# A change to a kernel

A Trainium2 kernel in Tile. Each change is traced through the code before it is run; then its result is given, and at the end why.

## The inputs

From the reference program:

~~~python
D_MODEL = 2048
BATCH = 1
SEQ = 256
DEPTH = 1
D_MIX = D_MODEL
ATTN_WIDTH = D_MIX // 2
HGRN_WIDTH = D_MIX - ATTN_WIDTH
ATTN_HEAD_DIM = 128
N_ATTN_HEADS = ATTN_WIDTH // ATTN_HEAD_DIM
HGRN_HEAD_DIM = 128
N_HGRN_HEADS = HGRN_WIDTH // HGRN_HEAD_DIM
IN_COLS = 3 * ATTN_WIDTH + 4 * HGRN_WIDTH
MOBA_BLOCK = 256
MOBA_TOPK = 3
MOBA_Q_BLOCK = 64
HGRN_CHUNK = 64
N_GROUPS = 4
EXPERTS_PER_GROUP = 4
N_EXPERTS = N_GROUPS * EXPERTS_PER_GROUP
TOPK_IN_GROUP = 2
D_EXPERT = D_MODEL // 2
RMS_EPS = 1e-6
kernel_name = "hymba_moba_hgrn2_hmoe_block"
_drawn_inputs = setup_inputs
def setup_inputs(seed: int = 0) -> dict:
    key = jax.random.key(seed)
    ks = jax.random.split(key, 16)
    f32 = jnp.float32
    def nrm(k, shape, scale):
        return jax.random.normal(k, shape, f32) * scale
    return {
        "x": nrm(ks[0], (BATCH, SEQ, D_MODEL), 1.0),
        "norm_mix_g": 1.0 + nrm(ks[1], (DEPTH, D_MODEL), 0.02),
        "w_in": nrm(ks[2], (DEPTH, D_MODEL, IN_COLS), D_MODEL ** -0.5),
        "hgrn_lb_logits": nrm(ks[3], (DEPTH + 1, HGRN_WIDTH), 0.5),
        "hgrn_out_norm_g": 1.0 + nrm(ks[4], (DEPTH, HGRN_HEAD_DIM), 0.02),
        "w_out": nrm(ks[5], (DEPTH, D_MIX, D_MODEL), D_MIX ** -0.5),
        "norm_ffn_g": 1.0 + nrm(ks[6], (DEPTH, D_MODEL), 0.02),
        "w_group_router": nrm(ks[7], (DEPTH, D_MODEL, N_GROUPS), D_MODEL ** -0.5),
        "b_group_router": nrm(ks[8], (DEPTH, N_GROUPS), 0.01),
        "w_expert_router": nrm(ks[9], (DEPTH, N_GROUPS, D_MODEL, EXPERTS_PER_GROUP), D_MODEL ** -0.5),
        "b_expert_router": nrm(ks[10], (DEPTH, N_GROUPS, EXPERTS_PER_GROUP), 0.01),
        "w_gate": nrm(ks[11], (DEPTH, N_EXPERTS, D_MODEL, D_EXPERT), D_MODEL ** -0.5),
        "w_up": nrm(ks[12], (DEPTH, N_EXPERTS, D_MODEL, D_EXPERT), D_MODEL ** -0.5),
        "w_down": nrm(ks[13], (DEPTH, N_EXPERTS, D_EXPERT, D_MODEL), D_EXPERT ** -0.5),
        "final_norm_g": 1.0 + nrm(ks[14], (D_MODEL,), 0.02),
    }
def setup_inputs(seed=0):
    import zlib
    import numpy as np
    out = dict(_drawn_inputs(seed))
    spreads = {}
    factors = {'hgrn_out_norm_g': 3.393,
     'b_group_router': 6.41,
     'b_expert_router': 21.365,
     'final_norm_g': 7.759,
     'norm_ffn_g': 4.038}
    for name, (base, spread) in spreads.items():
        noise = np.random.default_rng([zlib.crc32(name.encode()), seed]).standard_normal(out[name].shape)
        drawn = base * np.exp(spread * noise) if base else spread * noise
        out[name] = __import__('jax').numpy.asarray(drawn.astype(out[name].dtype))
    for name, factor in factors.items():
        out[name] = (out[name] * factor).astype(out[name].dtype)
    return out
~~~

## The kernel

This version passes the check below. Parts that the changes do not touch are left out, as marked.

~~~python
from collections import deque
from contextlib import ExitStack, nullcontext
import concourse.bass as bass
import concourse.tile as tile
from concourse import mybir
from concourse.bass import ds
from concourse._compat import with_exitstack
F32 = mybir.dt.float32
F32R = mybir.dt.float32r
BF16 = mybir.dt.bfloat16
I32 = mybir.dt.int32
U8 = mybir.dt.uint8
AF = mybir.ActivationFunctionType
ALU = mybir.AluOpType
AX = mybir.AxisListType
PSUM = bass.MemoryType.PSUM
P = 128
T = 256
NT = 2
D = 2048
NC = D // P
H = 8
DH = 128
NG = 4
NE = 16
DE = 1024
CAP = 64
EPS = 1e-6
SCALE = DH ** -0.5
FAR = 1000.0
LEVELS = (1, 2, 4, 8, 16, 32, 64)
# ... lines 32 to 39 left out
):
    nc = tc.nc
    mm = nc.tensor.matmul
    V = nc.vector
    S = nc.scalar
    cst = ctx.enter_context(tc.tile_pool(name="cst", bufs=1, side="left"))
    xpool = ctx.enter_context(tc.tile_pool(name="xpool", bufs=1, side="left"))
    cm = tc.alloc_tile_pool(name="cm", bufs=1, side="right")
    arena = ctx.enter_context(tc.tile_pool(name="arena", bufs=1, side="left"))
    pm = tc.alloc_tile_pool(name="pm", bufs=1, space=PSUM)
    def single(s, shape, dtype=F32, name="ar"):
        return arena.tile(shape, dtype, name=name, tag=f"s{s}")
    def double(d, shape, dtype=F32, name="ar"):
        return arena.tile(shape, dtype, name=name, tag=f"d{d}")
    shared = {k: double(k, [P, 2, 2048], name=f"sh{k}") for k in (1, 2, 3, 8)}
    def half(s):
        if s == 0:
            return single(0, [P, 2048], name="sg")
        return shared[s[0]][:, s[1]]
    def pair(s):
        t = half(s).rearrange("p (a b) -> p a b", a=2)
        return t[:, 0], t[:, 1]
    def pbig():
        return pm.tile([P, 1024], F32, name="pp", tag="pp", bufs=2)
    def psmall():
        return pm.tile([P, 512], F32, name="pw", tag="pw", bufs=3)
# ... lines 66 to 79 left out
    lastraw = None
    def issue_raw(i, hs=None):
        nonlocal lastraw
        if i < len(wseq):
            src, c, k, col = wseq[i]
            w = 2048 // k
            raw = half((8, i % 2)).rearrange("p (k w) -> p k w", k=k)
            for h in hs or ((0, k),):
                lastraw = nc.sync.dma_start(
                    out=raw[:, h[0]:h[1]], in_=src[:, c + h[0]:c + h[1], col:col + w]).ins
            raws[i] = raw
    X = xpool.tile([P, NT, D], F32, name="X")
    xv = x[0].rearrange("(n p) d -> p n d", p=P)
    grow = cm.tile([16, P], F32, name="grow")
    S.dma_start(out=grow, in_=norm_mix_g.rearrange("o (c p) -> (o c) p", p=P))
    rows = cm.tile([32, P], F32, name="rows")
    frow = cst.tile([16, P], F32, name="frow")
    def load_x(a, b):
        nc.sync.dma_start(out=X[:, :, a:b], in_=xv[:, :, a:b])
# ... lines 99 to 102 left out
    def more_raw(a, b):
        nc.sync.dma_start(out=first_raw[:, a:b], in_=src0[:, c0_ + a:c0_ + b, col0_:col0_ + 512])
# ... lines 105 to 111 left out
    S.dma_start(out=rows[0:16], in_=norm_ffn_g.rearrange("o (c p) -> (o c) p", p=P))
    S.dma_start(out=rows[16:32], in_=hgrn_lb_logits.rearrange("a (h p) -> (a h) p", p=P))
    S.dma_start(out=frow, in_=final_norm_g.rearrange("(c p) -> c p", p=P))
    gfe = cst.tile([P, NC], F32, name="gfe")
    ident = cst.tile([P, P], F32, name="ident")
# ... lines 117 to 119 left out
    ones_f = cm.tile([P, 1], F32, name="ones_f")
    nc.gpsimd.memset(ones_f, 1.0)
    masks = {}
    for m in LEVELS[:5]:
        nb = 64 // m
        mf = cm.tile([P, nb, m], F32, name="mf", tag="mf", bufs=2)
# ... lines 126 to 130 left out
        mk = cm.tile([P, nb, m], U8, name=f"mask{m}")
        nc.gpsimd.tensor_copy(mk, mf)
        masks[m] = mk
    dist0 = cm.tile([P, P], F32, name="dist0")
    dist1 = cm.tile([P, T], F32, name="dist1")
# ... lines 136 to 141 left out
    slot = cst.tile([P, P], F32, name="slot")
    nc.gpsimd.iota(slot.rearrange("p (a s) -> p a s", a=2), pattern=[[0, 2], [1, CAP]],
                   base=-int(FAR), channel_multiplier=0, allow_small_or_imprecise_dtypes=True)
    before = cst.tile([P, P], BF16, name="before")
# ... lines 146 to 148 left out
    ones = cst.tile([P, P], BF16, name="ones")
    nc.gpsimd.memset(ones, 1.0)
    fold = cst.tile([P, 20], F32, name="fold")
# ... lines 152 to 155 left out
    trif = cst.tile([P, 4, 4], F32, name="trif")
# ... lines 157 to 159 left out
    tri = cst.tile([P, 4, 4], U8, name="tri")
    nc.gpsimd.tensor_copy(tri, trif)
    ssq = cst.tile([P, NT, 5], F32, name="ssq")
    small8 = cst.tile([P, 8], F32, name="small8")
    rf = small8[:, 0:2]
    nc.gpsimd.memset(rf, 1.0)
    rin = cm.tile([P, NT], F32, name="rin")
    def rstd(dst, src, width):
        V.tensor_scalar(dst, src, 1.0 / width, EPS, ALU.mult, ALU.add)
        V.reciprocal(dst, dst)
        S.activation(dst, dst, AF.Sqrt)
# ... lines 171 to 175 left out
    cols = cst.tile([P, 48], F32, name="cols")
    gmix = cols[:, 0:16]
    gffn = cols[:, 16:32]
    def columns(dst, src, k):
        pc = psmall()
        nc.tensor.transpose(pc[:, :k], src, ident[:k, :k])
        return V.tensor_copy(dst, pc[:, :k])
    wps = psmall()
    def warm(k):
        for i in range(k):
            tc.keep_in_program_order(mm(wps[:, 0:P], ident, ident, start=True, stop=True))
# ... lines 187 to 190 left out
    def step(k=1):
        while k and bgq:
            try:
                next(bgq[0])
                k -= 1
            except StopIteration:
                bgq.popleft()
    def drain():
        while bgq:
            step()
# ... lines 201 to 205 left out
    NEARLY = len(early_loads)
# ... lines 207 to 209 left out
    def source(idx, a, b):
        e, kind, i = pieces[idx]
        if kind < 2:
            return (w_gate, w_up)[kind][0, e].rearrange("(b p q) f -> p b q f", p=P, q=4)[
                :, i, a:b, :]
        return w_down[0, e].rearrange("(z p j) d -> p z j d", p=P, j=4)[
            :, i // 2, i % 2 * 2 + a:i % 2 * 2 + b, :]
# ... lines 217 to 248 left out
    def units():
# ... lines 250 to 253 left out
        for hf in range(2):
# ... lines 255 to 275 left out
            yield t[:, 0], t[:, 1]
    def proj_t(hook=None):
        pp = pbig()
        def put(*a, **kw):
            r = mm(*a, **kw)
            if hook:
                tc.keep_in_program_order(r)
# ... lines 283 to 303 left out
    def proj_n(aTh, aTl, c0=0, c1=NC, w=512):
        pp = pbig().rearrange("p (n f) -> p n f", n=2)[:, :, 0:w]
        c = c0
        while c < c1:
            for hi, lo in units():
# ... lines 309 to 316 left out
                step(4 if w == 256 else 2 if c0 else 1)
        return pp
    def h_chunks(c):
        pt = psmall().rearrange("p (k t) -> p k t", k=2)
        for k in range(2):
            for n in range(NT):
                tr = nc.tensor.transpose(pt[:, k, n * P:(n + 1) * P],
                                         X[:, n, (c + k) * P:(c + k + 1) * P], ident)
                tc.keep_in_program_order(tr)
        for k in range(2):
            dh, dl = hTh[c // 8][:, c % 8 + k], hTl[c // 8][:, c % 8 + k]
            h_last[0] = S.activation(dh, pt[:, k], AF.Copy, scale=gmix[:, c + k:c + k + 1]).ins
            hl = V.scalar_tensor_tensor(dl, pt[:, k], gmix[:, c + k:c + k + 1], dh.bitcast(F32),
                                        ALU.mult, ALU.subtract).ins
        h_made[c // 2] = h_last[0], hl
    rd = cm.tile([P, 2, T], F32, name="rd")
    rB = rd[:, 0]
    dg = rd[:, 1].rearrange("p (n t) -> p n t", n=NT)
    lb = cm.tile([P, H], F32, name="lb")
    lbc = cm.tile([P, H], F32, name="lbc")
    gno = cm.tile([P, DH], F32, name="gno")
    bias = cst.tile([P, 20], F32, name="bias")
    wr = cm.tile([P, NC, 32], F32, name="wr")
    nc.gpsimd.memset(wr, 0.0)
    gfr = cm.tile([P, NC], F32, name="gfr")
    def early():
        for i in range(4):
            for n in range(NT):
                with tc.issue_after(h_last[0]):
                    jk = cst.tile([P, 512], BF16, name="jk", tag="jk", bufs=1)
                    S.activation(jk, X[:, n, i * 512:(i + 1) * 512], AF.Square,
                                 accum_out=ssq[:, n, i:i + 1])
        V.tensor_reduce(rin, ssq[:, :, 0:4], AX.X, ALU.add)
        rstd(rin, rin, D)
        yield
        for n in range(NT):
            V.tensor_scalar(dg[:, n], ident, rin[:, n:n + 1], None, ALU.mult)
        pr_ = psmall()
        mm(pr_[:, :T], ones_f.to_broadcast([P, P]), dg.rearrange("p n t -> p (n t)"), start=True, stop=True)
        V.tensor_copy(rB, pr_[:, :T])
        yield
        columns(cols[:, 16:48], rows, 32)
        lbm = cm.tile([P, H], F32, name="lbm")
        lbe = cm.tile([P, 2, H], F32, name="lbe")
# ... lines 361 to 363 left out
        S.activation(lbe, lbe, AF.Exp)
        V.tensor_tensor(lbm, lbe[:, 0], lbe[:, 1], ALU.add)
        V.reciprocal(lbm, lbm)
        V.tensor_tensor(lb, lbe[:, 0], lbm, ALU.mult)
        V.tensor_scalar(lbc, lb, -1.0, 1.0, ALU.mult, ALU.add)
        yield
    small = deque()
    def later_load(dst, src):
        small.append(lambda: nc.sync.dma_start(out=dst, in_=src))
    later_load(gno, hgrn_out_norm_g[0:1, :].to_broadcast([P, DH]))
    later_load(gfe.rearrange("p (b q) -> p b q", q=4),
# ... lines 375 to 386 left out
    def hgrn(f, k, q, AT, sc, later):
        for h2 in range(2):
            pa = psmall().rearrange("p (a t) -> p a t", a=4)
            for a in range(4):
                h, n = 2 * h2 + a // 2, a % 2
                ts = slice(n * P, (n + 1) * P)
                mm(pa[:, a], k[:, h, ts], q[:, h, ts], start=True, stop=True)
            V.tensor_tensor(AT[:, 2 * h2:2 * h2 + 2].rearrange("p h n t -> p (h n) t"), pa,
                            ident.unsqueeze(1).to_broadcast([P, 4, P]), ALU.mult)
        V.tensor_tensor(q, q, f, ALU.mult)
        yield
        G = f
        go = 0
        for m in LEVELS:
            pa = psmall().rearrange("p (a j) -> p a j", a=8)
            for h in range(4):
                for n in range(NT):
                    ts = slice(n * P, (n + 1) * P)
                    if m < 32:
                        mm(pa[:, 2 * h + n], k[:, h, ts],
                           q[:, h, ts].rearrange("p (b z m) -> p b z m", z=2, m=m)[:, :, 1],
                           start=True, stop=True)
                    else:
                        for s in range(0, P, 2 * m):
                            c = n * P + s
                            mm(pa[s:s + m, 2 * h + n, 0:m], k[:, h, c:c + m],
                               q[:, h, c + m:c + 2 * m], start=True, stop=True)
            nbt = T // (2 * m)
            Gp = G.rearrange("p h (b z) -> p (h b) z", z=2)
# ... lines 416 to 421 left out
            if m < 64:
# ... lines 423 to 426 left out
                G = G2
            if m < 32:
                V.copy_predicated(
                    AT.rearrange("p h n (b z m) -> p (h n) b z m", z=2, m=m)[:, :, :, 1],
                    masks[m].unsqueeze(1).to_broadcast([P, 8, 64 // m, m]),
                    pa.rearrange("p a (b m) -> p a b m", m=m))
            else:
                for s in range(0, P, 2 * m):
                    V.tensor_copy(AT.rearrange("p h n t -> p (h n) t")[s:s + m, :, s + m:s + 2 * m],
# ... lines 436 to 439 left out
        for h in range(4):
            mm(pa[:, h], k[:, h, 0:P], q[:, h, P:T], start=True, stop=True)
        S.activation(off, pa, AF.Copy)
        yield
        while "vv" not in later:
# ... lines 445 to 447 left out
        os_ = cm.tile([P, NT, 4], F32, name="os", tag="os", bufs=2)
        for n in range(NT):
            po = psmall().rearrange("p (h e) -> p h e", h=4)
            for h in range(4):
                hs = slice(h * DH, (h + 1) * DH)
                mm(po[:, h], AT[:, h, n], vv[:, n, hs], start=True, stop=n == 0)
                if n == 1:
                    mm(po[:, h], off[:, h], vv[:, 0, hs], start=False, stop=True)
            S.activation(o[:, n], po, AF.Copy)
            for h in range(4):
                jk = cm.tile([P, DH], BF16, name="jko", tag="jko", bufs=2)
                S.activation(jk, po[:, h], AF.Square, accum_out=os_[:, n, h:h + 1])
            yield
        rstd(os_, os_, DH)
        for n in range(NT):
            for h in range(4):
# ... lines 464 to 467 left out
    def gate_out(g, sg, later):
# ... lines 469 to 471 left out
        for h2 in range(2):
            pt = psmall().rearrange("p (h t) -> p h t", h=2)
            for k in range(2):
                for n in range(NT):
                    nc.tensor.transpose(pt[:, k, n * P:(n + 1) * P], og[:, n, 2 * h2 + k], ident)
            cs = slice(4 * g + 2 * h2, 4 * g + 2 * h2 + 2)
            S.activation(oTh[1][:, cs], pt, AF.Copy)
            V.tensor_tensor(oTl[1][:, cs], pt, oTh[1][:, cs].bitcast(F32), ALU.subtract)
            yield
    def attention(g, qT, kT, s1, sc, later):
# ... lines 482 to 484 left out
        for h in range(4):
            mm(pa[:, h], qT[:, h, 0:P], kT[:, h, 0:P], start=True, stop=True)
        for h in range(4):
            V.scalar_tensor_tensor(s0[:, h], dist0, slopes[h], pa[:, h], ALU.mult, ALU.add)
        yield
        for h2 in range(2):
            pa = psmall().rearrange("p (h t) -> p h t", h=2)
            for k in range(2):
                h = 2 * h2 + k
                mm(pa[:, k], qT[:, h, P:T], kT[:, h], start=True, stop=True)
            for k in range(2):
                h = 2 * h2 + k
                V.scalar_tensor_tensor(s1[:, h], dist1, slopes[h], pa[:, k], ALU.mult, ALU.add)
            yield
        mx = cm.tile([P, 8], F32, name="mx", tag="mx", bufs=2)
        sm = cm.tile([P, 8], F32, name="sm", tag="sm", bufs=2)
        V.tensor_reduce(mx[:, 0:4], s0, AX.X, ALU.max)
        V.tensor_reduce(mx[:, 4:8], s1, AX.X, ALU.max)
        V.tensor_scalar(mx, mx, -SCALE, None, ALU.mult)
        for n, s in ((0, s0), (1, s1)):
            for h in range(4):
                i = 4 * n + h
                S.activation(s[:, h], s[:, h], AF.Exp, bias=mx[:, i:i + 1], scale=SCALE,
                             accum_out=sm[:, i:i + 1])
        yield
        V.reciprocal(sm, sm)
        for n, s in ((0, s0), (1, s1)):
            for h in range(4):
                i = 4 * n + h
                V.tensor_scalar(s[:, h], s[:, h], sm[:, i:i + 1], None, ALU.mult)
        yield
        while "vA" not in later:
            yield
        vA = later["vA"]
        for h2 in range(2):
            po = psmall().rearrange("p (h t) -> p h t", h=2)
            for k in range(2):
                h = 2 * h2 + k
                pT = sc[:, 512 + 384 * h:896 + 384 * h].rearrange("p (b t) -> p b t", b=3)
                pa = psmall().rearrange("p (b t) -> p b t", b=4)
                nc.tensor.transpose(pa[:, 0], s0[:, h], ident)
                nc.tensor.transpose(pa[:, 1], s1[:, h, 0:P], ident)
                nc.tensor.transpose(pa[:, 2], s1[:, h, P:T], ident)
                S.activation(pT, pa[:, 0:3], AF.Copy)
                yield
                hs = slice(h * DH, (h + 1) * DH)
                mm(po[:, k], vA[:, 0, hs], pT[:, 0:2].rearrange("p b t -> p (b t)"),
                   start=k == 0, stop=False, skip_group_check=True)
                mm(po[:, k, P:T], vA[:, 1, hs], pT[:, 2], start=False, stop=k == 1,
                   skip_group_check=True)
            cs = slice(4 * g + 2 * h2, 4 * g + 2 * h2 + 2)
            S.activation(oTh[0][:, cs], po, AF.Copy)
            V.tensor_tensor(oTl[0][:, cs], po, oTh[0][:, cs].bitcast(F32), ALU.subtract)
            yield
    def heads(t):
        return t.rearrange("p (h t) -> p h t", h=4)
    def tiles(t):
        return t.rearrange("p (n f) -> p n f", n=NT)
    def att_block(g, a, hook=None):
        later = {}
        kT, qT = map(heads, pair(a[0]))
# ... lines 546 to 553 left out
        V.tensor_tensor(qT, ps, rBh, ALU.mult)
        bgq.append(attention(g, qT, kT, s1, half(a[2]), later))
        ps = proj_n(hTh, hTl)
        for n in range(NT):
            S.activation(vA[:, n], ps[:, n], AF.Copy, scale=rin[:, n:n + 1])
        later["vA"] = vA
    def rec_block(g, a):
# ... lines 561 to 565 left out
        for h in range(4):
            hh = 4 * g + h
            V.tensor_scalar(f[:, h], f[:, h], lbc[:, hh:hh + 1], lb[:, hh:hh + 1],
                            ALU.mult, ALU.add)
        V.tensor_scalar(k, f, -1.0, 1.0, ALU.mult, ALU.add)
        ps = proj_t()
        q, qs = map(heads, pair(a[1]))
# ... lines 573 to 576 left out
        AT = AT.rearrange("p (h n t) -> p h n t", h=4, n=NT)
        vv = tiles(vv)
        o, sg = pair(a[3])
        later["o_"] = o.rearrange("p (n h e) -> p n h e", n=NT, h=4)
        bgq.append(hgrn(f, k, q, AT, half(a[4]), later))
        ps = proj_n(hTh, hTl)
        for n in range(NT):
            S.activation(vv[:, n], ps[:, n], AF.Copy, scale=rin[:, n:n + 1])
        later["vv"] = vv
        ps = proj_n(hTh, hTl)
        sg = tiles(sg)
        for n in range(NT):
            S.activation(sg[:, n], ps[:, n], AF.Sigmoid, scale=rin[:, n:n + 1])
            V.scalar_tensor_tensor(sg[:, n], ps[:, n], rin[:, n:n + 1], sg[:, n],
                                   ALU.mult, ALU.mult)
# ... lines 592 to 597 left out
    pl = pm.tile([64, T], F32, name="pl")
    x2 = X
    def mmo(*a, **k):
        tc.keep_in_program_order(mm(*a, **k))
    def transpose(dst, src):
        tc.keep_in_program_order(nc.tensor.transpose(dst, src, ident))
    plt = [None]
    sq4 = small8[:, 4:6]
    def out_block(b, col, w, pp, last):
        bs = slice(col, col + w)
        for n in range(NT):
            V.tensor_tensor(x2[:, n, bs], x2[:, n, bs], pp[:, n], ALU.add)
            if last:
                jk = cst.tile([P, 512], BF16, name="jk", tag="jk", bufs=1)
                S.activation(jk[:, 0:w], x2[:, n, bs], AF.Square, accum_out=ssq[:, n, b:b + 1])
        yield
        if not last:
            return
        k = w // P
        for j in range(0, k, 2):
            xT = xTs[xi[0] % 2]
            xi[0] += 1
            xj = x2[:, :, bs].rearrange("p n (q j) -> p n j q", j=k)
            if b == 4:
                for n in range(NT):
# ... lines 623 to 626 left out
                for n in range(NT):
                    for i in range(2):
                        mmo(plt[0][:, n], xT[:, i, n * P:(n + 1) * P],
                            wr[:, col // P + j + i, 0:20], start=False, stop=i == 1,
                            skip_group_check=True)
                return
            pt = psmall().rearrange("p (j t) -> p j t", j=2)
            for i in range(2):
                for n in range(NT):
                    nc.tensor.transpose(pt[:, i, n * P:(n + 1) * P], xj[:, n, j + i], ident)
            V.tensor_copy(xT, pt)
            yield
# ... lines 639 to 642 left out
        if b == 3:
            V.tensor_reduce(sq4, ssq[:, :, 0:4], AX.X, ALU.add)
            V.tensor_scalar(sq4, sq4, EPS * D, None, ALU.add)
            lt = dist1[0:64]
            V.tensor_copy(lt, pl)
            plt[0] = psmall()[:, :40].rearrange("p (n e) -> p n e", n=NT)
            for n in range(NT):
                mm(plt[0][:, n], lt[:, n * P:(n + 1) * P], fold[0:64], start=n == 0, stop=False,
                   skip_group_check=True)
            yield
    xTs = [cm.tile([P, 2, T], F32, name="xT"), rd]
    xi = [0]
    for hf, blocks in ((0, half0), (1, half1)):
        for b, (col, w) in enumerate(blocks):
            pp = proj_n(oTh, oTl, 8 * hf, 8 * hf + 8, w)
            bgq.append(out_block(b, col, w, pp, hf == 1))
        if hf == 0:
            tc.keep_in_program_order(S.activation(rf[:, 0:1], rf[:, 0:1], AF.Sqrt))
    drain()
    while nxt < NEARLY:
        load()
    busy = pbig()
    def keep_busy(k, ps, lhs, rhs):
        for i in range(k):
            mmo(ps[0:lhs.shape[1], 0:P], lhs, rhs, start=True, stop=True)
    keep_busy(3, busy, ident, ident)
    r2 = small8[:, 2:4]
    V.tensor_tensor(r2, sq4, ssq[:, :, 4], ALU.add)
    V.reciprocal(r2, r2)
    S.activation(r2, r2, AF.Sqrt, scale=float(D))
    Z = cst.tile([P, 5, NT, 4], F32, name="Z")
    for n in range(NT):
        V.scalar_tensor_tensor(Z[:, :, n], plt[0][:, n].rearrange("p (g e) -> p g e", g=5),
                               r2[:, n:n + 1], bias.rearrange("p (g e) -> p g e", g=5),
                               ALU.mult, ALU.add)
    Zf = Z.rearrange("p g n e -> p (g n) e")
    ma = cst.tile([P, 10], F32, name="ma")
    vm = cst.tile([P, 10], F32, name="vm")
    tmp = cst.tile([P, 10, 4], F32, name="tmp")
    rank = cst.tile([P, 10, 4], F32, name="rank")
    M2 = cst.tile([P, 8, 4], F32, name="M2")
    E2 = cst.tile([P, 8, 4], F32, name="E2")
    G1 = cst.tile([P, 8], F32, name="G1")
    G1n = G1.rearrange("p (g n) -> p n g", n=NT)
    keep_busy(6, busy, Z.rearrange("p g n e -> p (g n e)"), ident)
    wins = dist1[:, 0:160].rearrange("p (a b c) -> p a b c", a=10, b=4)
    ties = xTs[0].rearrange("p j t -> p (j t)")[:, 0:160].rearrange("p (a b c) -> p a b c", a=10, b=4)
# ... lines 690 to 692 left out
    V.copy_predicated(wins, tri.unsqueeze(1).to_broadcast([P, 10, 4, 4]), ties)
    V.tensor_reduce(rank, wins, AX.X, ALU.add)
    V.tensor_scalar(G1n, rank[:, 8:10], 0.0, None, ALU.is_equal)
    gm = G1.rearrange("p (g n) -> p g n", n=NT).unsqueeze(3).to_broadcast([P, 4, NT, 4])
    selb = cst.tile([P, 4, NT, 4], BF16, name="selb")
    V.scalar_tensor_tensor(selb.rearrange("p g n e -> p (g n) e"), rank[:, 0:8], 2.0,
                           G1.unsqueeze(2).to_broadcast([P, 8, 4]), ALU.is_lt, ALU.mult)
    pr = psmall()[:, :48].rearrange("p (a g e) -> p a g e", a=3, g=4)
    mmo(pr[:, 0], before, selb[:, :, 0], start=True, stop=True)
    mmo(pr[:, 1], ones, selb[:, :, 0], start=True, stop=False)
    mmo(pr[:, 1], before, selb[:, :, 1], start=False, stop=True)
    mmo(pr[:, 2], ones, selb[:, :, 0], start=True, stop=False)
    mmo(pr[:, 2], ones, selb[:, :, 1], start=False, stop=True)
    keep_busy(3, busy, ident, ident)
    rk = cst.tile([P, NT, 4, 4], F32, name="rk")
    for n in range(NT):
        V.scalar_tensor_tensor(rk[:, n], selb[:, :, n], -FAR, pr[:, n], ALU.mult, ALU.add)
    rk4 = rk
    rk = rk.rearrange("p n g e -> p n (g e)")
    cmax = cst.tile([P, 1], F32, name="cmax")
    gs = small8[:, 4:6]
    fac = cst.tile([P, 8], F32, name="fac")
    comb = cst.tile([P, 4, NT, 4], F32, name="comb")
    over = cst.tile([P, NT, 4, 4], F32, name="over")
    cmaxi = cst.tile([1, 1], I32, name="cmaxi")
    def cmax_of_ranks():
        with tc.issue_after(pg_last[0]):
            V.tensor_reduce(cmax, prc, AX.X, ALU.max)
            V.tensor_copy(cmaxi, cmax[:1])
    def weights_of_routes():
        V.tensor_reduce(ma, Zf, AX.X, ALU.max)
        V.tensor_scalar(M2, rank[:, 0:8], 2.0, None, ALU.is_lt)
        V.tensor_tensor(Zf, Zf, ma.unsqueeze(2).to_broadcast([P, 10, 4]), ALU.subtract)
        S.activation(Zf, Zf, AF.Exp)
        V.tensor_tensor(E2, Zf[:, 0:8], M2, ALU.mult)
        V.tensor_reduce(fac, E2, AX.X, ALU.add)
        V.reciprocal(fac, fac)
        V.tensor_reduce(gs, Zf[:, 8:10], AX.X, ALU.add)
        V.reciprocal(gs, gs)
        V.tensor_tensor(tmp[:, 8:10], Zf[:, 8:10], G1n, ALU.mult)
        V.tensor_reduce(vm[:, 8:10], tmp[:, 8:10], AX.X, ALU.max)
        V.tensor_tensor(gs, gs, vm[:, 8:10], ALU.mult)
        facv = fac.rearrange("p (g n) -> p g n", g=4)
# ... lines 736 to 741 left out
    prc = tmp.rearrange("p a e -> p (a e)")[:, 0:16]
    S.activation(prc, pr[:, 2].rearrange("p g e -> p (g e)"), AF.Copy)
    cm.release()
    pm.release()
    mp = tc.alloc_tile_pool(name="mp", bufs=1, side="right")
    pq = tc.alloc_tile_pool(name="pq", bufs=1, space=PSUM)
    def advance():
        if nxt < len(loads):
            load()
    def piece(e, kind, i):
        return loaded.pop((e * 3 + kind) * 4 + i)
    def pscr():
        return pq.tile([P, 512], F32, name="pt", tag="pt", bufs=2)
    def ptwo(name):
        return pq.tile([P, 2, 512], F32, name=name, tag="two", bufs=2)
    pg_last = [None]
    xg_made = []
    def gather_matrix(e):
        pg = mp.tile([P, NT, CAP], F32, name="pg")
        for n in range(NT):
            pg_last[0] = V.tensor_scalar(pg[:, n], slot[:, :CAP], rk[:, n, e:e + 1],
                                         r2[:, n:n + 1], ALU.is_equal, ALU.mult).ins
        return pg
    def gather(pg):
        xn = mp.tile([P, 2, 512], F32, name="xn")
        for j in range(2):
            ps = pscr()
            for n in range(NT):
                for z in range(2):
                    b = 2 * j + z
                    mmo(ps[64 * z:64 * z + 64], pg[:, n], x2[:, n, b * 512:(b + 1) * 512],
                        start=n == 0, stop=n == 1)
            S.activation(xn[:, j], ps, AF.Copy)
        return xn
    def turn(xn):
        xg = mp.tile([P, NC, CAP], F32, name="xg")
        for j in range(2):
            pt = pscr().rearrange("p (q z s) -> p q z s", q=4, z=2)
            xq = xn[:, j].rearrange("s (p q) -> s q p", q=4)
            for q in range(4):
                transpose(pt[:, q].rearrange("p z s -> p (z s)"), xq[:, q])
            for z in range(2):
                c0 = (2 * j + z) * 4
                V.tensor_tensor(xg[:, c0:c0 + 4], pt[:, :, z],
                                gfe[:, c0:c0 + 4].unsqueeze(2).to_broadcast([P, 4, CAP]),
                                ALU.mult)
        return xg
    def gather_turned(xg, pg, b, q0, q1, pt):
        xb = x2[:, :, b * 512:(b + 1) * 512].rearrange("t n (p q) -> t n q p", q=4)
        for q in range(q0, q1):
            for n in range(NT):
                mmo(pt[:, q], xb[:, n, q], pg[:, n], start=n == 0, stop=n == 1)
        if q1 == 4:
            xg_made.append(V.tensor_tensor(
                xg[:, 4 * b:4 * b + 4], pt,
                gfe[:, 4 * b:4 * b + 4].unsqueeze(2).to_broadcast([P, 4, CAP]), ALU.mult).ins)
    def scatter_matrix(e):
        pcm = mp.tile([P, NT, P], F32, name="pcm")
        for n in range(NT):
            V.tensor_scalar(pcm[:, n], slot, rk[:, n, e:e + 1], comb[:, e // 4, n, e % 4:e % 4 + 1],
                            ALU.is_equal, ALU.mult)
        pt = pscr().rearrange("p (n s) -> p n s", n=4)
        for n in range(NT):
            transpose(pt[:, n], pcm[:, n])
        pT = mp.tile([P, NT, P], F32, name="pT")
        V.tensor_copy(pT, pt[:, 0:2])
        return pT
    acc = [None, None]
    def scatter(e, pT, osb):
        for j in range(2):
            for n in range(NT):
                ps = ptwo("psc")
                for z in range(2):
                    lo = 64 * z
                    mmo(ps[:, z], pT[lo:lo + 64, n], osb[lo:lo + 64, j], start=True, stop=True)
                bs = slice(j * 1024, (j + 1) * 1024)
                V.tensor_tensor(acc[n][:, bs], x2[:, n, bs] if e == 0 else acc[n][:, bs],
                                ps.rearrange("p z f -> p (z f)"), ALU.add)
    def stream(ps, xg, e, kind):
        for i in range(4):
            for h, wt in enumerate(piece(e, kind, i)):
                for k in range(2):
                    c = 4 * i + 2 * h + k
                    for z in range(2):
                        o = k * 1024 + z * 512
                        mmo(ps[64 * z:64 * z + 64], xg[:, c], wt[:, o:o + 512],
                            start=c == 0, stop=c == NC - 1)
                if (e, kind, i) == (0, 0, 0):
# ... lines 830 to 832 left out
            yield i
    out_v = out[0].rearrange("(n p) d -> p n d", p=P)
    fs = cst.tile([P, NT, 4], F32, name="fs")
    def final_gain():
        gf = single(1, [P, D], name="gf")
        for q in range(4):
            ps = pscr().rearrange("p (c f) -> p c f", c=4)
            for c in range(4):
                mmo(ps[:, c], ident[0:16, 4 * q + c:4 * q + c + 1].to_broadcast([16, P]), frow,
                   start=True, stop=True)
            S.activation(gf[:, q * 512:(q + 1) * 512], ps.rearrange("p c f -> p (c f)"), AF.Copy)
        return gf
    pg = gather_matrix(0)
    cmax_of_ranks()
    xg = mp.tile([P, NC, CAP], F32, name="xg")
    def pturn():
        return pscr()[:, 0:256].rearrange("p (q s) -> p q s", q=4)
    gather_turned(xg, pg, 0, 0, 4, pturn())
    pt1 = pturn()
    gather_turned(xg, pg, 1, 0, 2, pt1)
    pend = None
    work = None
    for e in range(NE):
        ga = pq.tile([P, 512], F32, name="ga")
        up = pq.tile([P, 512], F32, name="up")
        for i in stream(ga, xg, e, 0):
            if e == 0 and i == 0:
                gather_turned(xg, pg, 1, 2, 4, pt1)
                gather_turned(xg, pg, 2, 0, 4, pturn())
                with tc.issue_after(xg_made[0]):
                    weights_of_routes()
            if e == 0 and i == 1:
                gather_turned(xg, pg, 3, 0, 4, pturn())
            if i == 0 and pend is not None:
                if e == 1:
                    acc[1] = single(0, [P, D], name="acc1")
                scatter(*pend)
            if i == 2 and e == 6:
                gf = final_gain()
        for i in stream(up, xg, e, 1):
            if i == 1:
                pT = scatter_matrix(e)
                pg = gather_matrix(e + 1) if e + 1 < NE else None
        if e == 0:
            rest = double(6, [P, 2, D], name="rest")
            acc[0] = rest[:, 0]
            work = rest[:, 1]
            osb = work[:, 0:1024].rearrange("p (j f) -> p j f", j=2)
            hid = work[:, 1024:1536]
            hT = work[:, 1536:2048].rearrange("p (j s) -> p j s", j=4)
        silu = S.activation(hid, ga, AF.Silu).ins
        if e == NE - 1:
            with tc.issue_after(silu):
                S.activation(rf[:, 0:1], rf[:, 0:1], AF.Sqrt)
        V.tensor_tensor(hid, hid, up, ALU.mult)
        if 0 < e < NE - 1:
            xn = gather(pg)
        pt = pscr().rearrange("p (j s) -> p j s", j=4)
        for j in range(4):
            transpose(pt[:, j], hid.rearrange("s (p j) -> s j p", j=4)[:, j])
        V.tensor_copy(hT, pt)
        if 0 < e < NE - 1:
            xg = turn(xn)
        pd = ptwo("pd")
        if e < NE - 1:
            for i in range(4):
                for h, wt in enumerate(piece(e, 2, i)):
                    z, j = i // 2, i % 2 * 2 + h
                    for blk in range(4):
                        lo = 64 * (blk % 2)
                        mmo(pd[lo:lo + 64, blk // 2], hT[:, j, z * 64:z * 64 + 64],
                            wt[:, blk * 512:(blk + 1) * 512], start=i + h == 0, stop=i + h == 4)
                if (e, i) != (0, 3):
                    advance()
            S.activation(osb, pd, AF.Copy)
            pend = (e, pT, osb)
        if e == 0:
            xg = turn(gather(pg))
    osl = osb.rearrange("p j (k f) -> p (j k) f", k=2)
    yt = double(late_loads[-9][1], [P, NT, D], name="y")
    y = [yt[:, n] for n in range(NT)]
    def spread(b):
        bs = slice(b * 512, (b + 1) * 512)
        pz = ptwo("pz")
        for n in range(NT):
            for z in range(2):
                mmo(pz[:, z, n * 256:(n + 1) * 256], pT[64 * z:64 * z + 64, n],
                    osl[64 * z:64 * z + 64, b], start=True, stop=True)
        for n in range(NT):
            V.tensor_tensor(acc[n][:, bs].rearrange("p (z f) -> p z f", z=2),
                            acc[n][:, bs].rearrange("p (z f) -> p z f", z=2),
                            pz[:, :, n * 256:(n + 1) * 256], ALU.add)
        for n in range(NT):
            jk = cst.tile([P, 512], BF16, name="jk", tag="jk", bufs=1)
            S.activation(jk, acc[n][:, bs], AF.Square, accum_out=fs[:, n, b:b + 1])
            (V if b == 3 else nc.gpsimd).tensor_tensor(y[n][:, bs], acc[n][:, bs], gf[:, bs],
                                                       ALU.mult)
    for b in range(4):
        for hf, wt in enumerate(piece(NE - 1, 2, b)):
            wt = wt.rearrange("p (c f) -> p c f", c=4)
            for j in range(4):
                for z in range(2):
                    mmo(pd[64 * z:64 * z + 64, b % 2, 0:256], hT[:, j, hf * 64:hf * 64 + 64],
                        wt[:, j, z * 256:(z + 1) * 256], start=hf == 0 and j == 0,
                        stop=hf == 1 and j == 3)
            if hf == 0 and b > 0:
                spread(b - 1)
        S.activation(osl[:, b], pd[:, b % 2, 0:256], AF.Copy)
    spread(3)
    V.tensor_reduce(rf, fs, AX.X, ALU.add)
    rstd(rf, rf, D)
    for hf in range(2):
        hs = slice(hf * 1024, (hf + 1) * 1024)
        V.tensor_scalar(y[0][:, hs], y[0][:, hs], rf[:, 0:1], None, ALU.mult)
        S.activation(y[1][:, hs], y[1][:, hs], AF.Copy, scale=rf[:, 1:2])
        for n in range(NT):
            nc.sync.dma_start(out=out_v[:, n, hs], in_=y[n][:, hs])
    pq.release()
    mp.release()
    overv = over.rearrange("p n g e -> p n (g e)")
    nover = nc.values_load(cmaxi[:1, :1], min_val=0, max_val=T)
    with tc.If(nover > CAP):
        with tc.tile_pool(name="ovp", bufs=1, space=PSUM) as ovp:
            free = [d for d in ring if d != late_loads[-9][1]]
            h2 = double(free.pop(), [P, NC, T], name="h2T")
            oc = small8[:, 6:8]
            xss = double(free.pop(), [P, NT, D], name="xs")
            for n in range(NT):
                xs = xss[:, n]
                V.tensor_scalar(xs, x2[:, n], r2[:, n:n + 1], None, ALU.mult)
                for c in range(NC):
                    pt = ovp.tile([P, P], F32, name="pt", tag="pt", bufs=2)
                    nc.tensor.transpose(pt, xs[:, c * P:(c + 1) * P], ident)
                    V.tensor_scalar(h2[:, c, n * P:(n + 1) * P], pt,
                                    gffn[:, c:c + 1], None, ALU.mult)
            hb = double(free.pop(), [P, 2, 2048], name="hb")
            hTo = hb[:, 0].rearrange("p (c t) -> p c t", c=8)
            hd = hb[:, 1, 0:1024].rearrange("p (n f) -> p n f", n=NT)
            wtt = [double(free.pop(), [P, 2, 4, 512], name="wto") for _ in range(2)]
            wts = [wtt[i // 2][:, i % 2] for i in range(4)]
            yot = double(free.pop(), [P, NT, D], name="yo")
            yo = [yot[:, n] for n in range(NT)]
            with tc.For_i(0, NE, 1) as e:
                wi = 0
                def rows4(src, c, c0):
                    nonlocal wi
                    wt = wts[wi % 4]
                    wi += 1
                    nc.sync.dma_start(out=wt, in_=src[0, ds(e, 1), c * P:(c + 4) * P,
                                                      c0:c0 + 512].rearrange(
                        "o (c p) f -> p (o c) f", p=P))
                    return wt
                V.tensor_copy(oc, overv[:, :, ds(e, 1)].rearrange("p n o -> p (n o)"))
                for fb in range(2):
                    for kind, src in ((0, w_gate), (1, w_up)):
                        ps = ovp.tile([P, NT, 512], F32, name="ps", tag="ps", bufs=2)
                        for c in range(0, NC, 4):
                            wt = rows4(src, c, fb * 512)
                            for k in range(4):
                                for n in range(NT):
                                    mm(ps[:, n], h2[:, c + k, n * P:(n + 1) * P],
                                       wt[:, k], start=c + k == 0, stop=c + k == NC - 1)
                        if kind == 0:
                            S.activation(hd, ps, AF.Silu)
                        else:
                            V.tensor_tensor(hd, hd, ps, ALU.mult)
                    for j in range(4):
                        for n in range(NT):
                            pt = ovp.tile([P, P], F32, name="pt", tag="pt", bufs=2)
                            nc.tensor.transpose(pt, hd[:, n, j * P:(j + 1) * P], ident)
                            V.tensor_copy(hTo[:, 4 * fb + j, n * P:(n + 1) * P], pt)
                for b in range(4):
                    ps = ovp.tile([P, NT, 512], F32, name="ps", tag="ps", bufs=2)
# ... lines 1006 to 1011 left out
                    for n in range(NT):
                        bs = slice(b * 512, (b + 1) * 512)
                        V.scalar_tensor_tensor(acc[n][:, bs], ps[:, n], oc[:, n:n + 1],
                                               acc[n][:, bs], ALU.mult, ALU.add)
            for n in range(NT):
                S.activation(yo[n], acc[n], AF.Square, accum_out=rf[:, n:n + 1])
                rstd(rf[:, n:n + 1], rf[:, n:n + 1], D)
                V.scalar_tensor_tensor(yo[n], acc[n], rf[:, n:n + 1], gf, ALU.mult, ALU.mult)
                nc.sync.dma_start(out=out_v[:, n], in_=yo[n])
_INS = ['x', 'norm_mix_g', 'w_in', 'hgrn_lb_logits', 'hgrn_out_norm_g', 'w_out', 'norm_ffn_g',
        'w_group_router', 'b_group_router', 'w_expert_router', 'b_expert_router',
        'w_gate', 'w_up', 'w_down', 'final_norm_g']
_OUTS = [((1, 256, 2048), 'float32')]
def kernel(**inputs):
# ... lines 1026 to 1029 left out
    from concourse.bass_utils import run_bass_kernel_spmd as _run
    nc = _bacc.Bacc("TRN2", target_bir_lowering=False, num_devices=1)
    arrays, args = {}, []
    for name in _INS:
        a = _np.ascontiguousarray(inputs[name])
        arrays[f"in_{name}_dram"] = a
        args.append(nc.dram_tensor(f"in_{name}_dram", a.shape, _mybir.dt.from_np(a.dtype),
                                   kind="ExternalInput").ap())
    for i, (shape, dtype) in enumerate(_OUTS):
        dt = _mybir.dt.from_np(_np.dtype(dtype))
        args.append(nc.dram_tensor(f"out_{i}_dram", shape, dt, kind="ExternalOutput").ap())
# ... lines 1041 to 1043 left out
    got = tuple(r.results[0][f"out_{i}_dram"] for i in range(len(_OUTS)))
    return got[0]
~~~

## The check

Each version is built for the chip and then run in the instruction-level simulator with its race detector on. The run must end, and the outputs must be finite and agree with the reference within bounds. A version can fail by a data race, a semaphore race, a deadlock, NaN or inf, wrong values, a read of memory that it has not written, or a refusal by the build. The simulator fills memory that was never written with NaN and refuses most reads of bytes that still belong to an earlier tile. Tile gives a tile its slot at its first write; tiles of one tag take their slots in the order in which the code first writes them, while other ready work may be reordered; a deadlock over slots is found when the kernel is built. The race detector takes semaphore waits and drains, with what follows from them, as order. Queue order serves between TensorE's matmuls and transposes, except in the row-tile case below; on another engine it does not order a compute instruction's write after an earlier compute instruction's read, whatever the distance. It also counts as data races, when nothing orders them, two engines on one PSUM bank and 32-partition quadrant, reads included; two matmuls from different row tiles of one tiling mode into one bank and quadrant; and two Pool instructions in which different Q7 cores both read or both write the same 16 partitions, the cores being counted from each operand's start partition. A wait on an engine's compute instruction covers its earlier compute instructions. Most reads of SBUF or PSUM bytes last written under another tensor's name are refused, padding included.

## Change 1, to the kernel above

~~~diff
--- before.py
+++ after.py
@@ -893,8 +893,8 @@
         V.tensor_copy(hT, pt)
         if 0 < e < NE - 1:
             xg = turn(xn)
-        pd = ptwo("pd")
         if e < NE - 1:
+            pd = ptwo("pd")
             for i in range(4):
                 for h, wt in enumerate(piece(e, 2, i)):
                     z, j = i // 2, i % 2 * 2 + h
@@ -911,42 +911,65 @@
     osl = osb.rearrange("p j (k f) -> p (j k) f", k=2)
     yt = double(late_loads[-9][1], [P, NT, D], name="y")
     y = [yt[:, n] for n in range(NT)]
+    part = [pscr(), pscr()]
+    for n in range(NT):
+        mmo(part[n], ident, acc[n][:, 1536:2048], start=True, stop=False, skip_group_check=True)
+    def halves(t, b):
+        return t[:, b * 512:(b + 1) * 512].rearrange("p (z f) -> p z f", z=2)
     def spread(b):
         bs = slice(b * 512, (b + 1) * 512)
+        if b == 3:
+            for i in range(4):
+                n, z = (i + i // 2) % 2, i % 2
+                mmo(part[n][:, z * 256:(z + 1) * 256], pT[64 * z:64 * z + 64, n],
+                    osl[64 * z:64 * z + 64, b], start=False, stop=i > 1, skip_group_check=True)
+            return
         pz = ptwo("pz")
         for n in range(NT):
             for z in range(2):
                 mmo(pz[:, z, n * 256:(n + 1) * 256], pT[64 * z:64 * z + 64, n],
                     osl[64 * z:64 * z + 64, b], start=True, stop=True)
         for n in range(NT):
-            V.tensor_tensor(acc[n][:, bs].rearrange("p (z f) -> p z f", z=2),
-                            acc[n][:, bs].rearrange("p (z f) -> p z f", z=2),
+            V.tensor_tensor(halves(acc[n], b), halves(acc[n], b),
                             pz[:, :, n * 256:(n + 1) * 256], ALU.add)
         for n in range(NT):
             jk = cst.tile([P, 512], BF16, name="jk", tag="jk", bufs=1)
             S.activation(jk, acc[n][:, bs], AF.Square, accum_out=fs[:, n, b:b + 1])
-            (V if b == 3 else nc.gpsimd).tensor_tensor(y[n][:, bs], acc[n][:, bs], gf[:, bs],
-                                                       ALU.mult)
+            nc.gpsimd.tensor_tensor(y[n][:, bs], acc[n][:, bs], gf[:, bs], ALU.mult)
     for b in range(4):
+        po = pq.tile([P, 512], F32, name="up" if b % 2 else "ga")[:, 0:256]
         for hf, wt in enumerate(piece(NE - 1, 2, b)):
             wt = wt.rearrange("p (c f) -> p c f", c=4)
             for j in range(4):
                 for z in range(2):
-                    mmo(pd[64 * z:64 * z + 64, b % 2, 0:256], hT[:, j, hf * 64:hf * 64 + 64],
+                    mmo(po[64 * z:64 * z + 64], hT[:, j, hf * 64:hf * 64 + 64],
                         wt[:, j, z * 256:(z + 1) * 256], start=hf == 0 and j == 0,
                         stop=hf == 1 and j == 3)
             if hf == 0 and b > 0:
                 spread(b - 1)
-        S.activation(osl[:, b], pd[:, b % 2, 0:256], AF.Copy)
+        S.activation(osl[:, b], po, AF.Copy)
+    V.tensor_reduce(rf, fs[:, :, 0:3], AX.X, ALU.add)
+    V.tensor_scalar(rf, rf, EPS * D, None, ALU.add)
     spread(3)
-    V.tensor_reduce(rf, fs, AX.X, ALU.add)
-    rstd(rf, rf, D)
-    for hf in range(2):
-        hs = slice(hf * 1024, (hf + 1) * 1024)
-        V.tensor_scalar(y[0][:, hs], y[0][:, hs], rf[:, 0:1], None, ALU.mult)
-        S.activation(y[1][:, hs], y[1][:, hs], AF.Copy, scale=rf[:, 1:2])
-        for n in range(NT):
-            nc.sync.dma_start(out=out_v[:, n, hs], in_=y[n][:, hs])
+    jk = cst.tile([P, 512], BF16, name="jk", tag="jk", bufs=1)
+    S.activation(jk, part[0], AF.Square, accum_out=fs[:, 0, 3:4])
+    V.tensor_copy(acc[1][:, 1536:], part[1])
+    V.scalar_tensor_tensor(y[1][:, 1536:], part[1], 1.0, acc[1][:, 1536:], ALU.mult, ALU.mult,
+                           accum_out=fs[:, 1, 3:4])
+    V.tensor_tensor(rf, rf, fs[:, :, 3], ALU.add)
+    V.reciprocal(rf, rf)
+    S.activation(rf, rf, AF.Sqrt, scale=float(D))
+    V.tensor_scalar(y[0][:, 0:1024], y[0][:, 0:1024], rf[:, 0:1], None, ALU.mult)
+    nc.sync.dma_start(out=out_v[:, 0, 0:1024], in_=y[0][:, 0:1024])
+    S.activation(y[1][:, 0:1024], y[1][:, 0:1024], AF.Copy, scale=rf[:, 1:2])
+    S.dma_start(out=out_v[:, 1, 0:1024], in_=y[1][:, 0:1024])
+    V.tensor_scalar(y[0][:, 1024:1536], y[0][:, 1024:1536], rf[:, 0:1], None, ALU.mult)
+    S.activation(y[1][:, 1024:1536], y[1][:, 1024:1536], AF.Copy, scale=rf[:, 1:2])
+    for n in range(NT):
+        V.scalar_tensor_tensor(y[n][:, 1536:], part[n], rf[:, n:n + 1], gf[:, 1536:],
+                               ALU.mult, ALU.mult)
+        (nc.sync, S)[n].dma_start(out=out_v[:, n, 1024:], in_=y[n][:, 1024:])
+    V.tensor_copy(acc[0][:, 1536:], part[0])
     pq.release()
     mp.release()
     overv = over.rearrange("p n g e -> p n (g e)")
~~~

### Trace

1. The hunks, in order.
- `pd = ptwo("pd")` moves under `if e < NE - 1`: tag "two", one tile fewer at e = 15.
- New `part = [pscr(), pscr()]`: two [128, 512] fp32 PSUM tiles, tag "pt", bufs=2, each seeded by an identity matmul from `acc[n][:, 1536:2048]`.
- `halves` is a helper for the old rearrange.
- `spread(3)` becomes four `start=False` matmuls into `part[n][:, z*256:(z+1)*256]`.
- The `y` product for b < 3 is always on GpSimd.
- New `po` tile per b, names "ga"/"up" in pool `pq`, columns 0:256, replacing `pd[:, b % 2]`.
- The tail: `rf` from `fs[:, :, 0:3]`, squares of `part`, new scaling and four output DMAs on SP and ScalarE, copies of `part` back into `acc`.

2. PSUM space in `pq`. "ga" 1 bank, "up" 1 bank, "pt" 2 × 1 bank, "two" 2 × 2 banks: 8 banks. `po` takes its tag from the names "ga" and "up" and has the same shape, so it adds nothing; `part` uses "pt". The total stays 8.

3. Can the slots deadlock?
- "pt": `part[0]` and `part[1]` hold both slots to the end. The previous "pt" tiles at e = 15 are the one in `scatter_matrix(15)`, released after `V.tensor_copy(pT, pt[:, 0:2])`, and the `hid` transpose tile, released after `V.tensor_copy(hT, pt)`. Neither depends on `part`. No printed `pscr()` call follows, and the overflow branch has its own pool `ovp`.
- "ga": `po` at b = 0 follows `ga` of e = 15, freed by the Silu. At b = 2 it follows `po` of b = 0, freed by `S.activation(osl[:, 0], po, AF.Copy)`.
- "up": b = 1 follows `V.tensor_tensor(hid, hid, up, ...)`, b = 3 follows the copy of b = 1.
- "two": `pz` for b = 0, 1, 2 rotates over two slots, freed by the VectorE adds.
Every release precedes its reuse in program order, so no cycle forms.

4. Is the seed read written? `acc[n]` is written in full by `scatter`, last by `scatter(*pend)` for expert 14 during e = 15, i = 0. `spread(0..2)` touches columns 0:1536 only. The seed `mmo(part[n], ident, acc[n][:, 1536:2048], start=True, ...)` has K = 128, M = 128, N = 512 in fp32, one bank. It clears that bank's written-bits on all four quadrants and sets them on all 512 columns. Later `start=False` writes therefore add, and no other `start=True` matmul reaches those banks in between. The arithmetic is acc plus scatter, as before.

5. The `po` groups. For each b, z = 0 writes partitions 0:64 and z = 1 writes 64:128, each with `start` at hf = 0, j = 0. These are different quadrants, so the clears do not cross. Both operands span 128 partitions, one row tile. `spread(b - 1)` in the middle writes `pz`, another bank. `osl[:, b]` is written from `po` before `spread(b)` reads it, a ScalarE to TensorE dependency on an SBUF tile.

6. `spread(3)` by hand, with `n, z = (i + i // 2) % 2, i % 2`:
- i = 0: n = 0, z = 0, `part[0][:, 0:256]`, operands at partitions 0:64.
- i = 1: n = 1, z = 1, `part[1][:, 256:512]`, operands at 64:128.
- i = 2: n = (2 + 1) % 2 = 1, z = 0, `part[1][:, 0:256]`, operands at 0:64.
- i = 3: n = (3 + 1) % 2 = 0, z = 1, `part[0][:, 256:512]`, operands at 64:128.
All four (n, z) pairs are covered. The column mapping equals the old one, where `pz[:, z, n*256:...]` was added to half z of block b. `stop=i > 1` marks the last write of each bank.

7. Do two row tiles write one bank and quadrant? `pT[64*z:64*z+64, n]` is [64, 128], so K = 64, M = 128, and each output covers all 128 partitions. By the Trainium skill, "TensorE: Matmul & The Clock Gate", the row tile position follows the operands' start partition, and matmuls on distinct row groups run concurrently, a few ns apart. So z = 0 is row tile 0 and z = 1 is row tile 64, in the same tiling mode. `part[1]` is a single 2 KiB bank. It receives i = 1 from row tile 64 and, directly after, i = 2 from row tile 0, on all four quadrants. `part[0]` receives i = 0 from row tile 0 and i = 3 from row tile 64.

8. What orders those pairs? `mmo` wraps the matmul in `tc.keep_in_program_order`, which fixes issue order on the TensorE queue. `skip_group_check=True` concerns the accumulation group. No wait, drain or other engine's instruction stands between i = 1 and i = 2. Their outputs are disjoint columns, so there is no write-after-write on bytes. Both need only `osl[:, 3]`, `pT` and the seed, which i = 0 and i = 1 already wait for. Tile gives these two TensorE instructions on one bank queue order only, and the check does not accept queue order across row tiles of one tiling mode in one bank and quadrant. The Trainium skill, "PSUM — Partial Sum Buffer", states that different row tiles may not access one bank at once, that software must synchronize them, and that such a pair in one bank and quadrant raises the collision error. The interleaving of n separates i = 0 from i = 1 and i = 2 from i = 3, but makes i = 1 and i = 2 neighbours in `part[1]`. The removed form wrote `pz[:, z, ...]`, with bank chosen by z, which gave each row tile its own bank; that separation is gone for b = 3. This is a bank conflict on every schedule.

9. The tail reads. ScalarE squares `part[0]`, VectorE copies and multiplies `part[1]`: different banks. VectorE later reads `part[0]` in the `scalar_tensor_tensor` that needs `rf`, which follows `fs[:, 0, 3:4]` from that ScalarE instruction. `V.tensor_copy(acc[0][:, 1536:], part[0])` is on the same tile, where Tile serializes two engines on one bank.

10. Operand legality. Each `scalar_tensor_tensor` has one PSUM tensor input, with `acc`, `gf` and the `rf` scalar in SBUF at partition 0. The GpSimd products use SBUF only. The ScalarE DMAs are plain fp32 copies. On `accum_out` for `scalar_tensor_tensor`, with ops mult and mult, the Trainium skill does not say whether the builder takes it or which reduction it applies; this remains a small risk of refusal.

11. The norm. `rf` = sum of three blocks + EPS·D + `fs[:, :, 3]`, then reciprocal, then sqrt(D · x), which equals 1/sqrt(mean + EPS). `y[1][:, 1536:]` first holds squares and is overwritten with `part[1] · rf · gf`. The DMAs cover 0:1024 and 1024:2048 for both n. Both `acc` tails are restored for the overflow branch. The values agree with the old code. `load`, `late_loads` and `ring` are left out and are not changed by the diff.

12. Weighing. Space, slots, first reads and arithmetic close. A build refusal over `accum_out` would come first but is only possible and rests on no printed line. The conflict of step 8 is certain once the run reaches `spread(3)`: i = 1 and i = 2 write `part[1]` from row tiles 64 and 0 with queue order alone. The forecast is a data race, a PSUM bank conflict between row tiles.

Verdict before the run: it fails with a data race (chance of passing: 7 in 100).

### Result

The version failed with a data race.

~~~text
PsumBankConflict: PSUM bank conflict (core 0): PE WRITE(pt_7045) and the earlier PE WRITE(pt_7045) both use PSUM bank 1, partitions 0-31, and nothing orders them: the earlier instruction is PE instruction #4998 and engine PE is only synchronized with PE instructions through #4996. PSUM collision: two Tensor Engine matmuls from different row tiles (stationary operands at SBUF partitions 64 and 0, tiling mode 64x128) write the same PSUM bank quadrant (partitions 0-127 and 0-127) without ordering. The PE array runs different row tiles of one tiling mode concurrently; on trn2 this is NRT error 1004 (PSUM_COLLISION) at 4 or more fp32 columns per matmul and silently wrong sums at 1-2 columns.
Prior Instruction I-7162 :  PE Matmult out=[dt.float32@pt_7045_set+256:[[512, 128], [1, 256]]] in=[dt.float32@rest_4207_set+264960:[[4096, 64], [1, 256]], dt.float32@pT_7016_set+16512:[[256, 64], [1, 128]]] start_tensor_calc=False stop_tensor_calc=False tile_size=(64, 128) tile_position=(64, 0) 
Current Instruction I-7163 :  PE Matmult out=[dt.float32@pt_7045_set:[[512, 128], [1, 256]]] in=[dt.float32@rest_4207_set+2816:[[4096, 64], [1, 256]], dt.float32@pT_7016_set+128:[[256, 64], [1, 128]]] start_tensor_calc=False stop_tensor_calc=True tile_size=(64, 128) tile_position=(0, 0)  update:S[PE_49]+=3
~~~

## Trying a fix

Steps 7 and 8 found it: in `pt_7045`, `part[1]`, I-7162 is i = 1 (row tile 64, offset 256) and I-7163 is i = 2 (row tile 0). `part[0]` has the same slip. Zero padding in dead `hid` gives every operand 128 rows, removing both row tiles.

~~~diff
--- before.py
+++ after.py
@@ -912,4 +912,5 @@
     yt = double(late_loads[-9][1], [P, NT, D], name="y")
     y = [yt[:, n] for n in range(NT)]
+    nc.gpsimd.memset(hid, 0.0)
     part = [pscr(), pscr()]
     for n in range(NT):
@@ -920,8 +921,6 @@
         bs = slice(b * 512, (b + 1) * 512)
         if b == 3:
-            for i in range(4):
-                n, z = (i + i // 2) % 2, i % 2
-                mmo(part[n][:, z * 256:(z + 1) * 256], pT[64 * z:64 * z + 64, n],
-                    osl[64 * z:64 * z + 64, b], start=False, stop=i > 1, skip_group_check=True)
+            for n in range(NT):
+                mmo(part[n], pT[:, n], hid, start=False, stop=True, skip_group_check=True)
             return
         pz = ptwo("pz")
@@ -948,5 +947,8 @@
             if hf == 0 and b > 0:
                 spread(b - 1)
-        S.activation(osl[:, b], po, AF.Copy)
+        if b < 3:
+            S.activation(osl[:, b], po, AF.Copy)
+    for z in range(2):
+        S.activation(hid[64 * z:64 * z + 64, z * 256:(z + 1) * 256], po[64 * z:64 * z + 64], AF.Copy)
     V.tensor_reduce(rf, fs[:, :, 0:3], AX.X, ALU.add)
     V.tensor_scalar(rf, rf, EPS * D, None, ALU.add)
~~~

Each `part` bank now takes a seed and one scatter matmul, both with K = 128, so queue order serves. The zero quarters of `hid` add nothing to the other column half. No tile is added; the transposes that read `hid` precede the memset, which spans all 128 partitions, so Pool cores match. The remaining risk is the tail that the race hid, above all the sum expected from `accum_out` of `scalar_tensor_tensor`. A pass is likely. Chance of passing: 83 in 100.

The patched version passed the check.

The run confirms that two 128-row matmuls close the fault; the patched version was not run on a chip. The patch cures it: no row tiles meet in either `part` bank. "every operand" holds for `spread(3)` only; `spread(0)` to `spread(2)` keep 64-row operands, one bank per z. Given up are the 64-row form and the single copy of the last block; a memset is added, and half of the `hid` operand is zeros.

## Why change 1 failed

The rule comes from the Trainium skill, "PSUM — Partial Sum Buffer": different row tiles may not access one bank at once, and software must synchronize them. `mmo` fixes issue order only. Before the change, `pz[:, z, ...]` gave each row tile its own bank.

A chip would meet the fault too: that page reports error 1004 from four fp32 columns per matmul, and these write 256 (on a chip: not run).

The trace in hindsight. Steps 6 to 8 decided it, and they hold.

Of the second pair of step 7, i = 0 and i = 3 in `part[0]`, the write i = 3 lies past the stop (not run in the failing version). The patched version does not have this pair, since each bank's scatter is one full-row matmul.

The build accepted `accum_out`, which settles the doubt of step 10 about a refusal. The tail of steps 9 and 11 ran first in the patched version, and its pass bears out the sum that the norm needs from `accum_out`. Steps 8 and 9 rested in part on Tile's ordering behaviour, which the printed lines do not show; step 5 took the partition span of `wt` from left-out loads.

To carry over. When a change re-lays the PSUM outputs of matmuls whose operands start at different partitions, such as 0 and 64, list the row tile and the bank of each write. One bank and quadrant should receive one row tile of a tiling mode unless a wait or a drain orders the writes; disjoint columns and issue order do not separate them.
